# A change to a kernel

A Trainium2 kernel in Tile. Each change is traced through the code before it is run; then its result is given, and at the end why.

## The inputs

From the reference program:

~~~python
D_MODEL = 1024
BATCH = 1
SEQ = 1024
DEPTH = 2
N_MIXERS = 2
GDN_HEADS = 8
GDN_HEAD_DIM = 128
GDN_DIM = GDN_HEADS * GDN_HEAD_DIM
GDN_CONV = 4
GDN_CHUNK = 64
S5_DIM = D_MODEL
S5_GROUP = 16
S5_GROUPS = S5_DIM // S5_GROUP
S5_STATE = 64
S5_CHUNK = 128
XA_HEADS = 4
XA_HEAD_DIM = 128
XA_DIM = XA_HEADS * XA_HEAD_DIM
MEM_LEN = 256
D_FF = 4 * D_MODEL
MIX_DIM = GDN_DIM + XA_DIM
GDN_IN = 4 * GDN_DIM + 2 * GDN_HEADS + XA_DIM
S5_IN = S5_DIM + XA_DIM
DN_ALPHA = (2 * DEPTH) ** 0.25
DN_BETA = (8 * DEPTH) ** -0.25
LN_EPS = 1e-5
RMS_EPS = 1e-6
N_GDN_LAYERS = (DEPTH + N_MIXERS - 1) // N_MIXERS
N_S5_LAYERS = DEPTH // N_MIXERS
kernel_name = "hybrid_gdn_s5_memxattn_deepnorm"
~~~

The reference program's inputs, by name, type and shape:

~~~text
x: float32 [1, 1024, 1024]
mem: float32 [1, 256, 1024]
w_kv_mem: float32 [2, 1024, 1024]
w_o: float32 [2, 1536, 1024]
ln1_g: float32 [2, 1024]
ln1_b: float32 [2, 1024]
ln2_g: float32 [2, 1024]
ln2_b: float32 [2, 1024]
mlp_w1: float32 [2, 1024, 4096]
mlp_w2: float32 [2, 4096, 1024]
gdn_w_in: float32 [1, 1024, 4624]
gdn_conv_w: float32 [1, 4, 3072]
gdn_a_log: float32 [1, 8]
gdn_dt_bias: float32 [1, 8]
gdn_norm_g: float32 [1, 128]
s5_w_in: float32 [1, 1024, 1536]
s5_a_re: float32 [1, 64, 64]
s5_a_im: float32 [1, 64, 64]
s5_b_re: float32 [1, 64, 64, 16]
s5_b_im: float32 [1, 64, 64, 16]
s5_c_re: float32 [1, 64, 16, 64]
s5_c_im: float32 [1, 64, 16, 64]
s5_log_dt: float32 [1, 64]
s5_d: float32 [1, 1024]
s5_w_glu: float32 [1, 1024, 1024]
s5_b_glu: float32 [1, 1024]
~~~

## The kernel

This version passes the check below. Parts that the changes do not touch are left out, as marked.

~~~python
import math
from contextlib import ExitStack
import numpy as np
import concourse.bass as bass
import concourse.tile as tile
from concourse import mybir
from concourse.masks import make_identity
F32 = mybir.dt.float32
F32R = mybir.dt.float32r
AF = mybir.ActivationFunctionType
ALU = mybir.AluOpType
AX = mybir.AxisListType
P = 128
T = 1024
D = 1024
KT = D // P
HALF = 512
# ... lines 18 to 20 left out
def f32(ap):
    return ap.bitcast(F32)
class Trunk:
# ... lines 24 to 33 left out
        self.ps = ctx.enter_context(tc.tile_pool(name="ps", bufs=1, space=bass.MemoryType.PSUM))
# ... lines 35 to 46 left out
    def settle(self, first, last, reach=0.0, ahead=15.0, passes=1, margin=0.0, late=0.0, hold=1e3, stay=(0.0, 0.0), turn_=0.0):
        E = mybir.EngineType
# ... lines 49 to 53 left out
        before = set().union(*[uses(i) for i in traced[:k0]])
# ... lines 55 to 92 left out
        for x, i in enumerate(ins):
            new, big, shared = [], 1, i.engine in (E.DVE, E.Pool)
# ... lines 95 to 138 left out
        after, then = [[] for _ in ins], [[] for _ in ins]
# ... lines 140 to 144 left out
        held, next_ = {}, [[] for _ in ins]
# ... lines 146 to 156 left out
        sets = [{AF.Exp: 0, AF.Tanh: 0, AF.Sin: 1, AF.Gelu_apprx_tanh: 2, AF.Sigmoid: 3}.get(i.func) if i.opcode == "Activation" else None for i in ins]
# ... lines 158 to 161 left out
        for _ in range(passes):
# ... lines 163 to 178 left out
            for t in turn:
                held = sum(1 for nm in users if self.home[nm][:2] == t and nm in before)
# ... lines 181 to 183 left out
            def room(x):
# ... lines 185 to 193 left out
            ready, wait = [0.0] * n, [len(d | f) for d, f in zip(deps, follow)]
# ... lines 195 to 269 left out
    def price(self, i, big):
        E = mybir.EngineType
# ... lines 272 to 283 left out
        if i.engine == E.PE:
# ... lines 285 to 289 left out
            part = i.outs[0].bass_ap.ap[0][1] / P
# ... lines 291 to 296 left out
        if i.engine == E.Activation:
            bank = self.home.get(i.ins[0].bass_ap.tensor.name, "s")[0] == "ps"
# ... lines 299 to 315 left out
    def tile(self, tag, shape, dt=F32, nm="t"):
        self.uid += 1
        t = self.sp.tile(shape, dt, tag=tag, name=f"{nm}_{self.uid}", bufs=self.TAGS[tag])
        self.home[t.tensor.name] = "sp", tag, self.TAGS[tag]
        return t
    def psum(self, tag="mm", nm="ps", shape=(P, HALF)):
        self.uid += 1
        t = self.ps.tile(list(shape), F32, tag=tag, name=f"{nm}_{self.uid}", bufs=self.BANKS[tag])
        self.home[t.tensor.name] = "ps", tag, self.BANKS[tag]
        return t
    def load_raw(self, src, nm="raw"):
        r = self.tile("raw", [P, 1024], F32, nm)
        self.nc.sync.dma_start(r, src)
        return r
    def load_split(self, src, tag, nm):
        nc = self.nc
        r = self.load_raw(src, nm + "r")
        hi = self.tile(tag, [P, 1024], F32R, nm + "h")
        lo = self.tile(tag, [P, 1024], F32R, nm + "l")
        nc.scalar.copy(hi, r)
        nc.vector.tensor_tensor(lo, r, f32(hi), op=ALU.subtract)
        return hi, lo
    def load_split2(self, src, tag, nm):
        nc = self.nc
        r = self.load_raw(src, nm + "r")
        out = []
        for c in range(2):
            hi = self.tile(tag, [P, HALF], F32R, nm + "h")
            lo = self.tile(tag, [P, HALF], F32R, nm + "l")
            s = r[:, c * HALF:(c + 1) * HALF]
            nc.scalar.copy(hi, s)
            nc.vector.tensor_tensor(lo, s, f32(hi), op=ALU.subtract)
            out.append((hi, lo))
        return out
    def mm3(self, ps, a, b, start, stop, onto=False):
        mm = self.nc.tensor.matmul
        mm(ps, a[0], b[0], start=start, stop=False, skip_group_check=onto)
        mm(ps, a[0], b[1], start=False, stop=False, skip_group_check=onto)
        mm(ps, a[1], b[0], start=False, stop=stop, skip_group_check=onto)
    def new_xT(self):
        return [self.new_half(h) for h in range(2)]
    def new_half(self, h):
        return tuple(self.tile("xT", [P, KT, HALF], F32R, f"xT{p}{h}") for p in "hl")
    def proj_half(self, w, xT, h, nm, banks=("mm",)):
        self.proj += 1
        ps = self.psum(banks[self.proj % len(banks)], nm)
        for k in range(KT):
            t, c = (w[k // 4], k % 4) if isinstance(w, list) else (w, k)
            c = slice(c * P, (c + 1) * P)
            self.mm3(ps, (t[0][:, c], t[1][:, c]), (xT[h][0][:, k, :], xT[h][1][:, k, :]), k == 0, k == KT - 1)
        return ps
    def proj_fm(self, src, xT, evac, nm, banks=("mm",)):
# ... lines 368 to 412 left out
        t = self.tile("xT", [P, 4, 1024], dt, nm)
# ... lines 414 to 465 left out
        ps = self.psum("pa", "xt", (P, 4, P))
# ... lines 467 to 472 left out
        for hi, lo in outs:
# ... lines 474 to 479 left out
        hi, lo = xT[tau // 4]
# ... lines 481 to 489 left out
            t = [self.tile("w1", [P, 2, HALF], F32R, "xB") for _ in range(4)]
            return [t[0:2], t[2:4]]
        t = self.tile("xT", [P, 2, 4, HALF], F32R, "xB")
# ... lines 493 to 503 left out
        hi = self.tile(tag, [P, HALF], F32R, nm + "h")
        lo = self.tile(tag, [P, HALF], F32R, nm + "l")
        nc.scalar.copy(hi, s)
        nc.vector.tensor_tensor(lo, s, f32(hi), op=ALU.subtract)
# ... lines 508 to 510 left out
        o = self.tile("h4", [P, HALF], F32, "hid") if self.home[x.tensor.name][0] == "ps" else x
# ... lines 512 to 523 left out
            A11 = self.tile("h4", [P, HALF], F32, "hid")
# ... lines 525 to 533 left out
        p1 = self.tile("h3", [P, HALF], F32, "p1")
# ... lines 535 to 548 left out
    def mlp_weights(self, i, n, more):
# ... lines 550 to 560 left out
        A21, A22 = (self.tile("h4", [P, HALF], F32, "w1r") for _ in range(2))
        for c, o in enumerate((A21, A22)):
            self.nc.sync.dma_start(o, self.a["w1"][i, 2 * n + 1][:, c * HALF:(c + 1) * HALF])
        new = lambda nm: self.tile("h3", [P, HALF], F32, nm)
# ... lines 565 to 572 left out
        O = {}
# ... lines 574 to 581 left out
    def mlp_pair(self, n, O, B, ahead, held):
        nc = self.nc
        V = nc.vector
        new = lambda nm: self.tile("h3", [P, HALF], F32, nm)
        X = {1: "11", 2: "21", 3: "22", 4: "n4", 5: "t1", 6: "t2", 7: "t3"}
        go = lambda m, ps, start: self.block(ps, O[m], B[X[m]], start)
# ... lines 588 to 656 left out
    def mlp_first(self, i, B, ahead, side):
        held = []
        self.layer = i
        O = self.mlp_weights(i, 0, not ahead)
        for n in range(16):
            nxt = self.mlp_weights(i, n + 1, n + 1 >= 4) if n < 15 else None
            self.mlp_pair(n, O, B, ahead, held)
            O = nxt
# ... lines 665 to 668 left out
        self.sets = [("mm", "mm", "pi", "po"), ("pa", "pa", "pa", "sc")]
# ... lines 670 to 678 left out
    def mlp_round(self, i, r, pairs, xd, acc, side):
# ... lines 680 to 684 left out
        r1, r2, t2 = self.quad(F32, "wr"), [], []
        for j, n in enumerate(pairs):
            if j == 4:
                r1.append(self.tile("raw", [P, 1024], F32, "wr"))
            w2(n, 0, r1[j])
        def source(m, j, n):
# ... lines 691 to 693 left out
                r2.append(self.tile("w1" if j < 4 else "raw", [P, 1024], F32, "wr"))
                w2(n, 1, r2[j])
            if m == 6:
                sub(r1[j][:, L], r1[j][:, R], r1[j][:, L])
                t2.append(acc["t2"][:, j] if j < 4 else self.tile("h4", [P, HALF], F32, "t2"))
# ... lines 699 to 706 left out
        left = {1: 0, 2: 1, 3: 6, 4: 2, 5: 3, 6: 4, 7: 5}
        into = {1: 0, 6: 1, 2: 0, 7: 3, 5: 3, 4: 2, 3: 1}
        held, fresh = {}, {0, 1, 2, 3}
        if "t2" not in acc:
            acc["t2"] = self.tile("xT", [P, 4, HALF], F32, "t2")
        for at, m in enumerate((1, 2, 6, 5, 7, 3, 4)):
            own, onto = at % 2, m in (6, 7, 4, 3)
            if not onto:
                held[own] = [self.psum(t, f"q{m}") for t in self.sets[own]]
            bank = held[own]
            for j, n in enumerate(pairs):
                s = self.tile("h3", [P, HALF], F32, "hr")
# ... lines 719 to 731 left out
                    x = self.tile("h4", [P, HALF], F32, "xr")
# ... lines 733 to 738 left out
    def operand(self, s, nm):
        nc = self.nc
        hi = self.tile("h2", [P, HALF], F32R, nm + "h")
        lo = self.tile("h1", [P, HALF], F32R, nm + "l")
        nc.scalar.copy(hi, s)
        nc.vector.tensor_tensor(lo, s, f32(hi), op=ALU.subtract)
        return hi, lo
# ... lines 746 to 750 left out
            r = self.tile("raw", [P, 1024], F32, "hr")
# ... lines 752 to 756 left out
                    both = self.tile("w1", [P, 2, HALF], F32R, "hk")
                    hi, lo = both[:, 0], both[:, 1]
                else:
                    hi, lo = (self.tile(("h3", "h4")[x], [P, HALF], F32R, "hk") for x in range(2))
# ... lines 761 to 785 left out
        early = self.tile("h1", [P, 3 * P], F32, "early")
# ... lines 787 to 798 left out
        self.bd = self.tile("h4", [P, 8, 64], F32, "bd")
        self.iv = self.tile("h4", [P, HALF], F32, "iv")
        self.zi = self.tile("h4", [P, 8, 64], F32, "zi")
# ... lines 802 to 814 left out
    def load_xT(self, wba, wt, part):
        nc = self.nc
        rows = self.x_rows
        raw = [t[:, n, :] for t in rows for n in range(4)]
        wr = self.tile("raw", [P, 1024], F32, "wir")
# ... lines 820 to 825 left out
        first = {0: slice(0, 256), 1: slice(256, 512), 3: slice(512, 1024)}
# ... lines 827 to 838 left out
        xT = self.new_xT()
        w0 = [self.tile("w1", [P, 1024], F32R, "wi" + "hl"[n]) for n in range(2)]
# ... lines 841 to 873 left out
    def gdn_load_x(self):
        nc = self.nc
        wba = self.tile("h1", [P, KT * 16], F32, "wba")
        wt = self.tile("h1", [P, KT, 2, 16], F32R, "wbah")
        ba = self.tile("h1", [P, 8, 16], F32, "ba")
        pt = self.psum("pa", "bat", (P, 8, 32))
        pss = [self.psum(("po", "sc")[h], "ba") for h in range(2)]
        def part(h, xT, k):
            ps = pss[h]
            nc.tensor.matmul(ps[:32, :], wt[:, k].rearrange("p s c -> p (s c)"), xT[h][0][:, k, :], start=k == 0, stop=False)
            nc.tensor.matmul(ps[:16, :], wt[:, k, 0, :], xT[h][1][:, k, :], start=False, stop=k == KT - 1)
        xT, w0 = self.load_xT(wba, wt, part)
# ... lines 886 to 890 left out
            bt = self.tile("h1", [P, HALF], F32, "baT")
# ... lines 892 to 902 left out
    def gates(self, ba):
        nc = self.nc
        G = lambda n: self.small.pop().rearrange("p (t h) -> p t h", t=8)
# ... lines 906 to 917 left out
        tmp = self.tile("h1", [P, 4, 8, 8], F32, "tmp")
# ... lines 919 to 946 left out
        gs = self.tile("h1", [P, P], F32, "gcT")
        gr = self.tile("h1", [P, 2, 8, 4], F32, "gcr")
# ... lines 949 to 963 left out
    def conv_silu(self, m, xT, outs, tag, w=None):
# ... lines 965 to 967 left out
        def evac(h, ps):
            b = h * HALF
            nc.scalar.copy(cv[:, 3 + b:3 + b + HALF], ps)
            o = outs[h]
            w = self.cw[:, m, :]
            nc.scalar.activation(o, ps, AF.Copy, scale=w[:, 3:4])
            for j in range(3):
                nc.vector.scalar_tensor_tensor(o, cv[:, b + j:b + j + HALF], w[:, j:j + 1], o, op0=ALU.mult, op1=ALU.add)
            th = self.tile(tag, [P, HALF], F32, "th")
            nc.scalar.activation(th, o, AF.Tanh, scale=0.5)
            nc.vector.scalar_tensor_tensor(o, th, 1.0, o, op0=ALU.add, op1=ALU.mult)
# ... lines 979 to 991 left out
    def gdn_keys(self, h, xT, w=None):
# ... lines 993 to 1013 left out
        kd = self.tile("h1", [P, 4, P], F32, "kd")
# ... lines 1015 to 1021 left out
        n = self.tile("h1", [P, 4, P], F32, "NT")
# ... lines 1023 to 1037 left out
    def gdn_inverse_(self, h0):
        nc = self.nc
        V, G = nc.vector, nc.gpsimd
        X = self.tile("h5", [P, HALF], F32, "X1")
        Y = self.tile("h5", [P, HALF], F32, "X2")
# ... lines 1043 to 1064 left out
        T21 = Y[:, 64:128].rearrange("p (i c) -> p i c", i=8)
        V.tensor_tensor(wv, bc(T8[:, 1], 2), bc(Z, 1), op=ALU.mult)
        V.tensor_reduce(T21, wv, axis=AX.X, op=ALU.add)
# ... lines 1068 to 1109 left out
    def gdn_invert_tiles(self, h):
# ... lines 1111 to 1114 left out
        bank = lambda: self.psum("pi", "iv", (P, 8, 64))
        mm = lambda *a: nc.tensor.matmul(*a, start=True, stop=True)
        flat = lambda x: x.rearrange("p t c -> p (t c)")
        copy = (nc.scalar.copy, V.tensor_copy)
        nm = self.tile("h4", [P, HALF], F32, "nm")
# ... lines 1120 to 1123 left out
        for hf in range(2):
# ... lines 1125 to 1132 left out
        ps = bank()
# ... lines 1134 to 1142 left out
        ps, pt = bank(), self.psum("pa", "iv", (P, 8, 64))
# ... lines 1144 to 1148 left out
        TT = self.TT[h] = [self.tile("h3", [P, 4, P], F32, "iv") for _ in range(2)]
        V.tensor_copy(v0, ps[:, 0:4])
        for hf in range(2):
# ... lines 1152 to 1155 left out
        ps, pt = bank(), self.psum("pa", "iv", (P, 8, 64))
# ... lines 1157 to 1159 left out
        x = self.tile("h4", [P, 8, 64], F32, "x2")
# ... lines 1161 to 1163 left out
        ps = bank()
        for t in range(8):
            mm(ps[q[t % 2], t // 2], x[q[1], t], TT[t // 4][q[1], t % 4, q[1]])
        for hf in range(2):
# ... lines 1168 to 1182 left out
        d = self.tile("h2", [P, 4, P], F32, "Dq")
# ... lines 1184 to 1203 left out
    def gdn_gate(self, h, xT):
        nc = self.nc
        self.zs[h] = []
        def evac(hf, ps):
            th = self.tile("h2", [P, HALF], F32, "thz")
            nc.scalar.activation(th, ps, AF.Tanh, scale=0.5)
            zc = self.tile("h2", [P, HALF], F32, "zc")
            nc.scalar.copy(zc, ps)
            nc.vector.scalar_tensor_tensor(th, th, 1.0, zc, op0=ALU.add, op1=ALU.mult)
            self.zs[h].append(th)
        return self.proj_steps(self.a["w_in"][24 + h], xT, evac, "wz")
    def gdn_projections(self, h, xT):
# ... lines 1216 to 1221 left out
        self.qT[h] = [self.tile("h2", [P, HALF], F32, "qT") for _ in range(2)]
        self.qe[h] = []
        queries = self.conv_silu(h, xT, self.qT[h], "h2")
        for hf in range(2):
# ... lines 1226 to 1231 left out
        self.vT[h] = [self.tile("h2", [P, HALF], F32, "vT") for _ in range(2)]
        values = self.conv_silu(16 + h, xT, self.vT[h], "h2")
        gate = self.gdn_gate(h, xT)
        for hf in range(2):
# ... lines 1236 to 1242 left out
        for hf in range(2 * more):
# ... lines 1244 to 1246 left out
    def gdn_fill(self, h, xT, wait=0.0):
# ... lines 1248 to 1261 left out
    def gdn_recur(self, h):
# ... lines 1263 to 1267 left out
            kd = [self.tile("h3", [P, 4, P], F32, "kdl") for _ in range(2)]
# ... lines 1269 to 1271 left out
        for hf in range(2):
            nc.sync.dma_start(kd[hf], self.kdd[h, hf])
        S = None
        for hf in range(2):
            po = self.psum("po", "po", (P, 4, P))
            for t in range(4):
# ... lines 1278 to 1281 left out
                else:
# ... lines 1283 to 1286 left out
                    nc.tensor.matmul(po[:, t, :], qe[hf][:, t * P:(t + 1) * P], S, start=True, stop=False)
                    yield
                pe = self.psum("sc", "pe", (P, P))
# ... lines 1290 to 1292 left out
                yield
                if tt < 7:
                    pS = self.psum("sc", "pS", (P, P))
# ... lines 1296 to 1301 left out
                nc.tensor.matmul(po[:, t, :], at[:, tt, :], e, start=S is None, stop=True)
# ... lines 1303 to 1305 left out
                if t < 3:
                    yield
            so = self.sso[:, 4 * hf:4 * hf + 4, h]
            on = self.tile("h3", [P, 4, P], F32, "on")
            nc.scalar.copy(on, po)
# ... lines 1311 to 1317 left out
            yield
    def gdn_out_last(self):
        nc = self.nc
        while self.outs:
            h, hf, on = self.outs.pop()
            pt = self.psum("pi", "ot", (P, 4, P))
            for t in range(4):
                nc.tensor.transpose(pt[:, t, :], on[:, t, :], self.ident)
            oT = self.tile("h3", [P, 8, 64], F32, "oT")
            nc.vector.scalar_tensor_tensor(oT.rearrange("p s n -> p n s"), pt.rearrange("p t (n s) -> p (t n) s", s=8), self.ng,
                                           self.zs[h][hf].rearrange("p (n s) -> p n s", s=8), op0=ALU.mult, op1=ALU.mult)
            nc.sync.dma_start(self.cat[h * P:(h + 1) * P].rearrange("d (s n) -> d s n", s=8)[:, :, 64 * hf:64 * hf + 64], oT)
    def mem_kv(self, i, kv, front):
        nc = self.nc
        mh, ml = [], []
        for c in range(2):
            r = self.load_raw(self.a["memT"][:, c * 1024:(c + 1) * 1024], "mem")
            for q in range(2):
# ... lines 1336 to 1339 left out
                else:
                    hi = self.tile("h5" if front else "h2", [P, 2, 256], F32R, "memh")
                    lo = self.tile("h5" if front else "h2", [P, 2, 256], F32R, "meml")
                nc.scalar.copy(hi.rearrange("p k m -> p (k m)"), s)
                nc.vector.tensor_tensor(lo.rearrange("p k m -> p (k m)"), s, f32(hi.rearrange("p k m -> p (k m)")), op=ALU.subtract)
                mh.append(hi)
                ml.append(lo)
        q4 = self.quad(F32R, "kv")
        kh, kl = (x.rearrange("p (h m) -> p h m", h=4) for x in q4[0:2])
        vh, vl = (x.rearrange("p (m d) -> p m d", m=2) for x in q4[2:4])
        kv.extend((kh, kl, vh, vl))
        for h in range(4):
            two = not front and h % 2 == 0
            w = self.load_split2(self.a["wk"][i, h], "h3", "wk") if two else [self.load_split(self.a["wk"][i, h], "w1", "wk")]
            ps = self.psum("mm", "mk")
            for k in range(KT):
                v, c = (w[k // 4], k % 4) if two else (w[0], k)
                c = slice(c * P, (c + 1) * P)
                self.mm3(ps[:, :256], (v[0][:, c], v[1][:, c]), (mh[k // 2][:, k % 2, :], ml[k // 2][:, k % 2, :]), k == 0, k == KT - 1)
            nc.scalar.copy(kh[:, h, :], ps[:, :256])
            nc.vector.tensor_tensor(kl[:, h, :], ps[:, :256], f32(kh[:, h, :]), op=ALU.subtract)
            yield
        pv = [self.psum(b, "mv") for b in (("pi", "sc") if front else ("po", "sc"))]
        for c in range(4):
            w = self.load_split(self.a["wv"][i, c], "w1", "wv")
            for m in range(2):
                for j in range(2):
                    k = 2 * c + j
                    s, t = slice(j * HALF, (j + 1) * HALF), slice(m * P, (m + 1) * P)
                    self.mm3(pv[m], (mh[c][:, j, t], ml[c][:, j, t]), (w[0][:, s], w[1][:, s]), k == 0, k == KT - 1)
            if c == 3:
                for m in range(2):
                    nc.scalar.copy(vh[:, m, :], pv[m])
                    nc.vector.tensor_tensor(vl[:, m, :], pv[m], f32(vh[:, m, :]), op=ALU.subtract)
            yield
    def attend_q(self, src, xT, tags):
        nc = self.nc
        w = self.load_split(src, "w1", "wq")
        for hf in range(2):
            ps = self.proj_half(w, xT, hf, "wq")
# ... lines 1380 to 1386 left out
            nc.vector.tensor_tensor(lo, ps, f32(hi), op=ALU.subtract)
            yield hi, lo
    def attend_s(self, q, kv, h, tags, banks):
        nc = self.nc
        kh, kl = kv[:2]
        scale = P ** -0.5
        pp = []
        for c in range(2):
            ps = self.psum(banks[c], "sc", (P, 2, 256))
            for j in range(2):
                t = slice((2 * c + j) * P, (2 * c + j + 1) * P)
                self.mm3(ps[:, j, :], (q[0][:, t], q[1][:, t]), (kh[:, h, :], kl[:, h, :]), True, True)
            mx = self.tile("st", [P, 6], F32, "mx")
            nc.vector.tensor_reduce(mx[:, 0:2], ps, axis=AX.X, op=ALU.max)
            nc.vector.tensor_scalar(mx[:, 0:2], mx[:, 0:2], -scale, None, op0=ALU.mult)
            p = self.tile(tags[2], [P, 2, 256], F32, "p")
            for j in range(2):
                nc.scalar.activation(p[:, j, :], ps[:, j, :], AF.Exp, bias=mx[:, j:j + 1], scale=scale, accum_out=mx[:, 2 + j:3 + j])
            nc.vector.reciprocal(mx[:, 4:6], mx[:, 2:4])
            for j in range(2):
# ... lines 1407 to 1417 stand in the diff
            lo = self.tile(tags[4], [P, HALF], F32R, "pTl")
            nc.scalar.copy(hi, ps)
            nc.vector.tensor_tensor(lo, ps, f32(hi), op=ALU.subtract)
            pt.append((hi, lo))
        return pt
    def attend_v(self, pt, kv, h, hf, permute):
        vh, vl = kv[2:]
        ps = self.psum("mm", "pv")
        d = slice(h * P, (h + 1) * P)
        for m in range(2):
            self.mm3(ps, (vh[:, m, d], vl[:, m, d]), pt[m], m == 0, m == 1)
        self.keep_rows(8 + h, hf, ps, permute)
    def keep_rows(self, k, hf, ps, permute):
        nc = self.nc
        o = self.tile("h3", [P, 8, 64], F32, "ct")
        rows = self.cat[k * P:(k + 1) * P]
        if permute:
            nc.scalar.copy(o.rearrange("p s n -> p n s"), ps.rearrange("p (n s) -> p n s", s=8))
            nc.sync.dma_start(rows.rearrange("d (s n) -> d s n", s=8)[:, :, 64 * hf:64 * hf + 64], o)
        else:
            of = o.rearrange("p s n -> p (s n)")
            nc.scalar.copy(of, ps)
            nc.sync.dma_start(rows[:, hf * HALF:(hf + 1) * HALF], of)
    def out_proj(self, i, y, done, early):
        nc = self.nc
        tags = iter(["h2"] * 9 + ["h3"] * 7 + ["h4"] * 2)
        wk, hk = [], [[], [], []]
        def part(src, hi, lo, tag):
            r = self.tile(tag, [P, HALF], F32, "or")
            nc.sync.dma_start(r, src)
            nc.scalar.copy(hi, r)
            nc.vector.tensor_tensor(lo, r, f32(hi), op=ALU.subtract)
        def weights(j):
            wk.append([])
            for c in range(2):
                wk[j].append([self.tile(next(tags), [P, HALF], F32R, "ow") for _ in range(2)])
                part(self.a["w_o"][i, 5 + j][:, c * HALF:(c + 1) * HALF], *wk[j][c], "h3")
        def row(j, h, hi, lo, tag):
            hk[j].append((hi, lo))
            part(self.cat[(5 + j) * P:(6 + j) * P, h * HALF:(h + 1) * HALF], hi, lo, tag)
        for took in self.out_seven(i, y, early):
            if took == "early":
                ch = self.tile("xT", [P, 6, HALF], F32R, "oc")
                weights(0)
                for j in range(2):
                    row(j, 0, ch[:, 2 * j], ch[:, 2 * j + 1], "h3")
            elif took == "late":
                weights(1)
                weights(2)
                row(2, 0, ch[:, 4], ch[:, 5], "h3")
            else:
                yield took
        for j in range(3):
            row(j, 1, *[self.tile(next(tags), [P, HALF], F32R, "oc") for _ in range(2)], "raw")
        for tau in range(8):
            yield from self.acc_steps(tau, hk, wk, self.adder(y[tau]), ("pi", "po", "sc"))
            done(tau)
    def out_seven(self, i, y, early):
        nc = self.nc
        V = nc.vector
        tt = lambda o, x, z, op: V.tensor_tensor(o, x, z, op=op)
        A_, S_ = ALU.add, ALU.subtract
        pairs = (8, 9), (10, 11), (0, 1), (2, 3)
        sets = [("mm", "mm", "pa", "pa")] * 2 if early else [("mm", "mm", "pi", "po"), ("pa", "pa", "pa", "sc")]
        w = self.a["w_o"][i]
        row = lambda k: self.cat[k * P:(k + 1) * P]
        L, R = slice(0, HALF), slice(HALF, 2 * HALF)
# ... lines 1485 to 1487 left out
                o.append(self.tile("xT", [P, 8, HALF], F32, "os"))
# ... lines 1489 to 1493 left out
        def sources(m, j):
            if j == 4:
                out = []
                for src, c in ((row(4), m in (4, 8)), (w[4], m in (3, 8))):
                    out.append(self.tile("h3", [P, HALF], F32, "o4"))
                    nc.sync.dma_start(out[-1], src[:, (L, R)[c]])
                return out
            aL, bL, aR, bR, rL, qL, rR, qR = (x[h][:, 4 * p + j] for x in (ab, rq) for h in range(2) for p in range(2))
            if m == 6:
                if j % 2 == 0:
                    spare.append([self.tile("w1", [P, 2, HALF], F32, "os") for _ in range(2)])
                s1, t2 = (x[:, j % 2] for x in spare[j // 2])
                tt(s1, aR, bR, A_)
                tt(rL, rR, rL, S_)
                tt(aR, aL, aR, S_)
                tt(t2, qR, rL, S_)
                tt(aL, s1, aL, S_)
            elif spare:
                s1, t2 = (x[:, j % 2] for x in spare[j // 2])
            if m == 7:
                tt(rR, qR, rR, S_)
                tt(bL, bL, aL, S_)
            if m == 4:
                tt(t2, qL, t2, S_)
            return {1: lambda: (aL, rL), 2: lambda: (bL, qL), 6: lambda: (aL, t2), 5: lambda: (s1, rL), 7: lambda: (aR, rR),
                    3: lambda: (bL, qR), 4: lambda: (bR, t2)}[m]()
        def operand(s, tag, nm):
            if isinstance(tag, str):
                t = self.tile(tag, [P, 2, HALF], F32R, nm)
                hi, lo = t[:, 0], t[:, 1]
            else:
                hi, lo = (self.tile(t, [P, HALF], F32R, nm) for t in tag)
            nc.scalar.copy(hi, s)
            tt(lo, s, f32(hi), S_)
            return hi, lo
        chain = {1: 0, 6: 0, 7: 0, 4: 0, 2: 1, 5: 1, 3: 1, 8: 0, 0: 1}
        into = {1: 0, 6: 1, 2: 0, 7: 3, 5: 3, 4: 2, 3: 1, 8: 3, 0: 0}
        held, fresh = {}, {0, 1, 2, 3}
        for m in (2, 1, 6, 7, 4, 5, 3, 8, 0):
            onto = m in (6, 7, 4, 3)
            if not onto:
                held[chain[m]] = [self.psum(t, f"o{m}") for t in sets[chain[m]]]
            bank = held[chain[m]]
            items = {0: (4,), 8: (4,), 3: range(5), 4: range(5)}.get(m, range(4))
            for j in items:
                left, right = sources(m, j)
# ... lines 1540 to 1564 left out
        self.yd = d("yd", [8, 8, P, P])
# ... lines 1566 to 1585 left out
    def s5_compact(self):
        nc = self.nc
        V, G = nc.vector, nc.gpsimd
        a = self.a
        sg = self.const("sg", [P, 1])
        G.memset(sg, 1.0)
        G.memset(sg[0:64], -1.0)
        self.sg = sg
# ... lines 1594 to 1599 left out
        tt = lambda o, x, y, op: V.tensor_tensor(o, x, y, op=op)
        M, A_, S_ = ALU.mult, ALU.add, ALU.subtract
# ... lines 1602 to 1637 left out
    def s5_phases(self):
# ... lines 1639 to 1641 left out
        M, A_, S_ = ALU.mult, ALU.add, ALU.subtract
# ... lines 1643 to 1650 left out
        room = self.tile("h5", [P, HALF], F32, "ph")
# ... lines 1652 to 1688 left out
    def combine(self, x, y, pr, pi, b, nm, tag="h5"):
# ... lines 1690 to 1692 left out
        gs = slice(4 * b, 4 * b + 4)
        xb, yb = (z[:, gs, :].unsqueeze(2).to_broadcast([P, 4, n, 16]) for z in (x, y))
        pr, pi = (z.rearrange("p d g -> p g d").unsqueeze(3).to_broadcast([P, 4, n, 16]) for z in (pr, pi))
        eng.tensor_tensor(o, xb, pr, op=ALU.mult)
        eng.tensor_tensor(w, yb, pi, op=ALU.mult)
        eng.tensor_tensor(o, o, w, op=ALU.add)
        return o
    def s5_coeffs(self, m):
        nc = self.nc
        V = nc.vector
        M, A_, S_ = ALU.mult, ALU.add, ALU.subtract
        tt = lambda o, x, y, op: V.tensor_tensor(o, x, y, op=op)
# ... lines 1705 to 1716 left out
        tt(co[:, 0], co[:, 0], x[:, 2], A_)
        tt(co[:, 1], x[:, 1], fr, M)
        tt(x[:, 2], x[:, 0], fi, M)
        tt(co[:, 1], co[:, 1], x[:, 2], S_)
        yield co
    def s5_mats(self, m, co, banks):
# ... lines 1723 to 1725 left out
        gl = [slice(4 * b, 4 * b + 4) for b in range(2)]
        h1 = []
        for b in range(2):
            h1.append(self.combine(co[:, 2], co[:, 3], re[:, 0:8, gl[b]], im[:, 0:8, gl[b]], b, "H1"))
            nc.gpsimd.dma_start(self.h1d[m, :, gl[b], 0:8], h1[b])
        dd = [self.dd(2 * m + b) for b in range(2)]
        pz = self.psum(banks[0], "pz", (P, 2, P))
        both = co.rearrange("p f g i -> p (f g i)")
        for b in range(2):
            for g in range(4):
                c = 16 * (4 * b + g)
                nc.tensor.matmul(pz[32 * g:32 * g + 32, b], both[:, c:c + 32], flat(h1[b][:, g]), start=True, stop=True)
# ... lines 1738 to 1743 left out
        for b in range(2):
# ... lines 1745 to 1747 left out
            pg = self.psum(banks[2 * b + 1], "pg", (P, 4, P))
# ... lines 1749 to 1753 left out
    def s5_u(self, m, xT):
        nc = self.nc
        u = self.s5t[:, T:2 * T] if m == 1 else self.s5t[:, 0:T]
        def evac(hf, ps):
            nc.scalar.copy(u.rearrange("p (s n) -> p s n", s=8)[:, 4 - 4 * hf:8 - 4 * hf], ps.rearrange("p (s n) -> p s n", s=4)[:, ::-1, :])
        w = self.load_split(self.a["w_in5"][m], "w1", "wu")
        evac(0, self.proj_half(w, xT, 0, "wu"))
        yield
        evac(1, self.proj_half(w, xT, 1, "wu"))
        nc.sync.dma_start(self.ud[m].rearrange("s c n -> c s n"), u.rearrange("p (s n) -> p s n", s=8))
        yield
# ... lines 1765 to 1768 left out
    def s5_driving(self, m):
        out = []
        for b in range(2):
            gs = slice(4 * b, 4 * b + 4)
            G1 = self.s5_load("G1", "h1", self.g1d[m, :, gs])
            c, q = (2 * m + b) % 8, m // 4
            tabs = []
            for x in range(2):
                t = self.tile("h2", [P, 4, P], F32, "tab")
# ... lines 1778 to 1782 left out
    def s5_reading(self, m):
        M0 = self.last_local if m == 7 else self.s5_local(m, self.s5t[:, T:2 * T])
        H = [self.s5_load("H1", "h2" if m == 7 else "h1", self.h1d[m, :, 4 * b:4 * b + 4, 1:9, :].rearrange("p g d o -> p g (d o)")) for b in range(2)]
# ... lines 1786 to 1791 left out
    def s5_drive(self, m, loads):
        nc = self.nc
        V = nc.vector
        M, A_ = ALU.mult, ALU.add
# ... lines 1796 to 1798 left out
        for b, (G1, tab) in enumerate(loads):
            g0 = 8 * m + 4 * b
            def swap(o, x):
                nc.scalar.copy(o[0:64], x[64:128])
                nc.scalar.copy(o[64:128], x[0:64])
            p1 = self.psum("pa", "p1", (P, 4, P))
            for g in range(4):
                nc.tensor.matmul(p1[:, g, :], G1[:, g], u[:, 4 * b + g, :], start=True, stop=True)
            r = self.tile("h1", [P, 4, P], F32, "r")
            t1 = self.tile("h3", [P, 4, P], F32, "t1")
            t2 = self.tile("h3", [P, 4, P], F32, "t2")
            swap(r, p1)
            V.tensor_tensor(t1, p1, tab[0], op=M)
            V.tensor_tensor(t2, r, tab[1], op=M)
            V.tensor_tensor(t1, t1, t2, op=A_)
            for g in range(4):
                V.tensor_tensor_scan(t2[:, g, :], self.r8[:, g0 + g:g0 + g + 1].to_broadcast([P, P]), t1[:, g, :], 0.0, M, A_)
            V.tensor_tensor(t1, t2, tab[1], op=M)
            V.tensor_tensor(r, t2, tab[0], op=M)
            swap(t2, t1)
            V.tensor_tensor(r, r, t2, op=A_)
            rs.append(r)
        return u, rs
    def s5_read(self, m, u, rs, M0, H):
        nc = self.nc
        for b, r in enumerate(rs):
            H1 = H[b]
            py = self.psum(("po", "pa")[b], "py", (P, 4, P))
            for g in range(4):
                nc.tensor.matmul(py[:, g, :], M0[:, 4 * b + g, :], u[:, 4 * b + g, :], start=True, stop=False)
                nc.tensor.matmul(py[:, g, 1:], H1[:, g], r[:, g, 0:P - 1], start=False, stop=True)
            zg = self.tile("h3", [P, 4, P], F32, "zg")
            nc.scalar.activation(zg, py, AF.Gelu_apprx_tanh)
            nc.sync.dma_start(self.yd[m].rearrange("s (o g) n -> (s o) g n", o=16)[:, 4 * b:4 * b + 4, :], zg)
    def dd(self, n):
        o = self.tile("S", [P, 16], F32, "dd")
        self.nc.vector.tensor_scalar(o, self.quads, self.dsk[:, n:n + 1], None, op0=ALU.mult)
# ... lines 1836 to 1885 stand in the diff
        def queries(h, hf):
            if hf == 0:
                q[h] = self.attend_q(self.a["w_in"][32 + h], xT, tags), []
            q[h][1].append(next(q[h][0]))
        def scores(h, hf):
            return self.attend_s(q[h][1][hf], kv, h, tags, banks[hf])
        queries(0, 0)
        queries(0, 1)
        p = [scores(0, 0)]
        for h in range(4):
# ... lines 1896 to 1901 left out
            ta = self.attend_t(p[0], tags)
# ... lines 1903 to 1906 left out
            tb = self.attend_t(p[1], tags)
            self.attend_v(ta, kv, h, 0, True)
            if h < 3:
                p = [scores(h + 1, 0)]
            else:
                self.take(last, 3.3)
# ... lines 1913 to 1919 stand in the diff
        banks = ("pi", "sc")
        kv = []
        mem = self.mem_kv(1, kv, True)
        def K(n):
            for _ in range(n):
                next(mem)
        def U(m, hf):
            if hf == 0:
                self.us[m % 2] = self.s5_u(m, xT)
            next(self.us[m % 2])
        def Q(h, hf):
            if hf == 0:
# ... lines 1932 to 1940 stand in the diff
            if m == 0:
                loads[0] = self.s5_driving(0)
            r[m] = self.s5_drive(m, loads.pop(m))
            if m < 7:
                loads[m + 1] = self.s5_driving(m + 1)
            r[m] += self.s5_reading(m)
        def read(m):
            self.s5_read(m, *r.pop(m))
        g = self.glu()
        G = lambda: next(g, None)
        self.last_local = self.s5_local(7, self.tile("scr", [P, 10 * P], F32, "ml")[:, :8 * P])
        todo = {"K": lambda: K(1), "D": drive, "R": read, "Q": Q, "S": S, "T": T, "V": V, "U": U, "G": G}
        for step in self.FRONT.split():
            todo[step[0]](*[int(c) for c in step[1:]])
    def run(self):
        nc = self.nc
        a = self.a
        d = lambda n, shape: self.dp.tile(shape, F32, tag=n, name=n)
        self.dsk = self.const("dsk", [P, 16])
        self.quads = self.const("quads", [P, 16])
        self.busy_start()
        self.gdn_consts()
        self.s5_scratch()
        self.wsum = d("wsum", [2, 4, 2, P, T])
        self.cat = d("cat0", [1536, T])
        xT, w0 = self.gdn_load_x()
        self.kTs = self.quad(F32, "kT")
        self.TT, self.qT, self.qe, self.vT, self.zs, self.outs = {}, {}, {}, {}, {}, []
        for h in range(2):
            for _ in self.gdn_keys(h, xT, (w0, None)[h]):
                pass
# ... lines 1972 to 1974 left out
        kv = []
        for _ in self.mem_kv(0, kv, False):
            pass
        tags = ("h4", "h3", "h2", "h2", "h2")
        fill = self.gdn_fill(0, xT, 30.0)
        self.memory_heads(xT, kv, tags, fill)
# ... lines 1981 to 1990 left out
        y = self.rows(x)
# ... lines 1992 to 1999 left out
        for _ in steps:
            pass
        self.cat = d("cat1", [1536, T])
        def u_front(xT):
            self.s5t = self.tile("xT", [P, 4 * T], F32, "s5t")
            self.us = [self.s5_u(m, xT) for m in range(2)]
            for u in self.us:
                next(u)
                yield
        xT = self.mlp_block(0, B, ahead, self.x1, self.s5_side, self.x2, u_front)
# ... lines 2010 to 2012 left out
        y = self.rows(self.x2)
        steps, B, ahead = self.block_end(1, y, self.x3)
        for _ in steps:
            pass
        self.mlp_block(1, B, ahead, self.x3, None, a["out"].rearrange("(n s) d -> s n d", s=8), None)
        self.settle(self.begin, self.nc.cur_bb.bb.instructions[-1], reach=40.0, ahead=1e9, margin=0.2, late=0.7, stay=(0.7, 4.0), turn_=0.04)
    def busy_start(self):
        nc = self.nc
        self.x_rows = [self.tile("xT", [P, 4, 1024], F32, "x") for _ in range(2)]
        ones = [self.x_rows[0][:, 1, :P], self.tile("h2", [P, P], F32, "ws")]
        for o in ones:
            nc.vector.memset(o, 1.0)
        ps = self.psum("mm", "ws", (P, P))
# ... lines 2026 to 2028 left out
    def rows(self, src):
        tags = iter(["h1"] * 7 + ["h5"] * 5 + ["h4"] * 4)
        y = [[self.tile(next(tags), [P, HALF], F32, "y") for c in range(2)] for tau in range(8)]
        for tau in range(8):
            for c in range(2):
                self.nc.sync.dma_start(y[tau][c], src[tau][:, c * HALF:(c + 1) * HALF])
        return y
    def block_end(self, i, y, xd):
        V = self.nc.vector
        B, ahead = {}, []
        def done(tau):
            if tau == 0:
                self.gb1 = self.load_gb(self.a["ln1_g"][i:i + 1], self.a["ln1_b"][i:i + 1])
            if tau in (0, 4):
                for m in (("11", "21"), ("22", "t1", "t2", "t3"))[tau // 4]:
# ... lines 2044 to 2051 left out
            pa, pc = (self.flipped(x) for x in y[tau])
            if tau < 4:
                for m, x, o in (("11", pa, y[tau][0]), ("21", pc, y[tau][1])):
# ... lines 2055 to 2060 left out
            t1, t2 = (as4(w[:, n * HALF:(n + 1) * HALF]) for n in range(2))
            V.tensor_tensor(t1, pa, a, op=ALU.subtract)
            fill("t1", t1)
            V.tensor_tensor(t2, pc, t1, op=ALU.subtract)
            fill("t2", t2)
            fill("22", pc)
            V.tensor_tensor(a, t2, a, op=ALU.subtract)
            fill("t3", a)
            V.tensor_tensor(c, c, t2, op=ALU.subtract)
            if tau == 7:
                self.mlp_ahead(i, 3, B, ahead)
                B["n4"] = self.x_parts("w1")
# ... lines 2073 to 2075 left out
    def mlp_block(self, i, B, ahead, xd, side, out, more):
        new = []
        def done(y, tau):
            if tau == 0:
                self.gb2 = self.load_gb(self.a["ln2_g"][i:i + 1], self.a["ln2_b"][i:i + 1])
                if more:
                    new.extend(self.new_xT())
# ... lines 2083 to 2091 left out
            if more and tau == 7:
                self.last_x(y, new, more(new))
            elif more and tau < 6:
                self.transpose_x(y[tau], tau, new)
        self.mlp_first(i, B, ahead, side)
        self.mlp_second(i, xd, done, side)
        return new
    def s5_side(self, fb, banks=None):
# ... lines 2100 to 2104 left out
        elif fb <= 4:
# ... lines 2106 to 2110 left out
        if 5 <= fb <= 12:
            co = next(self.coeffs.pop(fb - 5))
            self.s5_mats(fb - 5, co, banks)
def tiles(w):
    n = w.shape[1] // 128
    return np.ascontiguousarray(w.reshape(8, 128, n, 128).transpose(2, 1, 0, 3).reshape(n, 128, 1024))
def layouts(x):
# ... lines 2118 to 2121 left out
    o["memT"] = c(x["mem"][0].T.reshape(8, 128, 256).transpose(1, 0, 2).reshape(128, 2048))
    o["wk"] = np.stack([tiles(x["w_kv_mem"][i][:, :512]) for i in range(2)])
    o["wv"] = c(x["w_kv_mem"][:, :, 512:].reshape(2, 4, 2, 128, 512).transpose(0, 1, 3, 2, 4).reshape(2, 4, 128, 1024))
    for n in ("ln1_g", "ln1_b", "ln2_g", "ln2_b"):
        o[n] = c(x[n])
    o["w1"] = np.stack([tiles(x["mlp_w1"][i]) for i in range(2)])
    o["w2"] = c(x["mlp_w2"].reshape(2, 32, 128, 1024))
    w = x["gdn_w_in"][0]
    o["w_in"] = tiles(np.concatenate([w[:, :4096], w[:, 4112:]], 1))
    o["wba"] = c(w[:, 4096:4112].reshape(8, 128, 16).transpose(1, 0, 2).reshape(128, 128))
    o["cw"] = c(x["gdn_conv_w"][0].reshape(4, 24, 128).transpose(2, 1, 0))
    o["al"] = c(x["gdn_a_log"].reshape(1, 8))
    o["dtb"] = c(x["gdn_dt_bias"].reshape(1, 8))
    o["ng"] = c(x["gdn_norm_g"].reshape(128, 1))
    swap = np.arange(1024).reshape(8, 8, 16).transpose(0, 2, 1).reshape(1024)
    w = x["s5_w_in"][0]
    o["w_in5"] = tiles(np.concatenate([w[:, :1024][:, swap], w[:, 1024:]], 1))
# ... lines 2139 to 2141 left out
    o["ldt"] = c(x["s5_log_dt"].reshape(1, 64))
    halves = lambda a: c(np.concatenate([a[:, :32], a[:, 32:]], 0))
    o["aim_t"] = halves(aim)
    o["ldt_t"] = c(x["s5_log_dt"].reshape(2, 32))
    b = [x[f"s5_b_{r}"][0].transpose(1, 0, 2) for r in ("re", "im")]
    o["b1"], o["b2"] = c(np.concatenate(b, 0)), c(np.concatenate(b[::-1], 0))
    d = [x[f"s5_c_{r}"][0].transpose(2, 0, 1) for r in ("re", "im")]
    o["c1"], o["c2"] = c(np.concatenate(d, 0)), c(np.concatenate(d[::-1], 0))
# ... lines 2150 to 2156 stand in the diff
    return o
_OUT = [T, D]
def kernel(**inputs):
    import concourse.bacc as _bacc
    from concourse.bass_utils import run_bass_kernel_spmd as _run
    nc = _bacc.Bacc("TRN2", target_bir_lowering=False, num_devices=1)
# ... lines 2163 to 2171 left out
    return r.results[0]["out_0_dram"].reshape(1, T, D)
~~~

## The check

Each version is built for the chip and then run in the instruction-level simulator with its race detector on. The run must end, and the outputs must be finite and agree with the reference within bounds. A version can fail by a data race, a semaphore race, a deadlock, NaN or inf, wrong values, a read of memory that it has not written, or a refusal by the build. The simulator fills memory that was never written with NaN and refuses most reads of bytes that still belong to an earlier tile. Tile gives a tile its slot at its first write; tiles of one tag take their slots in the order in which the code first writes them, while other ready work may be reordered; a deadlock over slots is found when the kernel is built.

## Change 1, to the kernel above

~~~diff
--- before.py
+++ after.py
@@ -1407,11 +1407,11 @@
                 nc.vector.tensor_scalar(p[:, j, :], p[:, j, :], mx[:, 4 + j:5 + j], None, op0=ALU.mult)
             pp.append(p)
         return pp
-    def attend_t(self, pp, tags):
+    def attend_t(self, pp, tags, banks=("po", "sc")):
         nc = self.nc
         pt = []
         for m in range(2):
-            ps = self.psum(("po", "sc")[m], "pT")
+            ps = self.psum(banks[m], "pT")
             for t in range(4):
                 nc.tensor.transpose(ps[:, t * P:(t + 1) * P], pp[t // 2][:, t % 2, m * P:(m + 1) * P], self.ident)
             hi = self.tile(tags[3], [P, HALF], F32R, "pTh")
@@ -1836,50 +1836,107 @@
         return o
     def glu(self):
         nc = self.nc
+        tt = nc.vector.tensor_tensor
+        A_, S_ = ALU.add, ALU.subtract
         bg = self.const("bglu", [P, 8])
         nc.sync.dma_start(bg, self.a["bglu"])
-        ws = [self.load_split(self.a["w_glu"][m], "w1", "wg") for m in range(2)]
-        zT = self.new_xT()
-        def rows(h, ks):
-            for k in ks:
-                r = self.tile("h2", [P, 4, P], F32, "zg")
-                nc.sync.dma_start(r, self.yd[k].rearrange("s c n -> c s n")[:, 4 * h:4 * h + 4])
-                r = r.rearrange("p s n -> p (s n)")
-                nc.scalar.copy(zT[h][0][:, k, :], r)
-                nc.vector.tensor_tensor(zT[h][1][:, k, :], r, f32(zT[h][0][:, k, :]), op=ALU.subtract)
-        for h in range(2):
-            rows(h, range(KT - 2))
-        for k in range(KT - 2, KT):
+        w, z, room = [], [], []
+        def load(t, rows, get):
+            for k in rows:
+                get(t[:, k], k)
+        def weights(c):
+            return lambda o, k: nc.sync.dma_start(o, self.a["w_glu"][k][:, c * HALF:(c + 1) * HALF])
+        def gated(h):
+            return lambda o, k: nc.sync.dma_start(o.rearrange("p (s n) -> p s n", s=4), self.yd[k].rearrange("s c n -> c s n")[:, 4 * h:4 * h + 4])
+        new = lambda nm: self.tile("xT", [P, KT, HALF], F32, nm)
+        w.append(new("gw"))
+        z.append(new("gz"))
+        for k in range(4):
+            load(w[0], (k,), weights(1))
+            load(z[0], (k,), gated(0))
+        yield
+        w.append(new("gw"))
+        z.append(new("gz"))
+        for k in range(4):
+            load(w[1], (k, 4 + k), weights(0))
+            load(z[1], (k,), gated(1))
+        for k in (4, 5, 6, 7):
             for h in range(2):
-                rows(h, (k,))
+                load(z[h], (k,), gated(h))
+            load(w[0], (k,), weights(1))
         yield
-        def evac(m, hf, ps):
-            sg = self.tile("h3", [P, HALF], F32, "sig")
-            nc.scalar.activation(sg, ps, AF.Sigmoid, bias=bg[:, m:m + 1])
-            z = self.tile("h4", [P, HALF], F32, "zz")
-            nc.vector.tensor_tensor(z, f32(zT[hf][0][:, m, :]), f32(zT[hf][1][:, m, :]), op=ALU.add)
-            nc.vector.tensor_tensor(sg, sg, z, op=ALU.mult)
-            nc.sync.dma_start(self.cat[m * P:(m + 1) * P, hf * HALF:(hf + 1) * HALF], sg)
-        def part(w, ps, hf, ks):
-            for k in ks:
-                c = slice(k * P, (k + 1) * P)
-                self.mm3(ps, (w[0][:, c], w[1][:, c]), (zT[hf][0][:, k, :], zT[hf][1][:, k, :]), k == 0, k == KT - 1)
-        first = [(m, hf) for hf in range(2) for m in range(2)]
-        pss = []
-        for n, (m, hf) in enumerate(first):
-            pss.append(self.psum(("pa", "pa", "pa", "pi")[n], "wg"))
-            part(ws[m], pss[-1], hf, range(KT - 2))
-            if n < 2:
+        def sources(m, j):
+            aL, aR, bL, bR = (w[c][:, 4 * p + j] for p in range(2) for c in range(2))
+            rL, rR, qL, qR = (z[c][:, 4 * p + j] for p in range(2) for c in range(2))
+            if m == 5:
+                if j % 2 == 0:
+                    room.append([self.tile("w1", [P, 2, HALF], F32, "gs") for _ in range(2)])
+                s, t2 = (x[:, j % 2] for x in room[j // 2])
+                tt(s, aR, bR, op=A_)
+                tt(rL, rR, rL, op=S_)
+            elif room:
+                s, t2 = (x[:, j % 2] for x in room[j // 2])
+            if m == 6:
+                tt(t2, qR, rL, op=S_)
+                tt(aR, aL, aR, op=S_)
+                tt(aL, s, aL, op=S_)
+            if m == 3:
+                tt(s, bL, aL, op=S_)
+            if m == 7:
+                tt(rL, qR, rR, op=S_)
+            if m == 4:
+                tt(t2, qL, t2, op=S_)
+            return {1: lambda: (aL, rL), 5: lambda: (s, rL), 6: lambda: (aL, t2), 3: lambda: (s, qR),
+                    7: lambda: (aR, rL), 4: lambda: (bR, t2), 2: lambda: (bL, qL)}[m]()
+        def operand(s, tag, nm):
+            if isinstance(tag, str):
+                t = self.tile(tag, [P, 2, HALF], F32R, nm)
+                hi, lo = t[:, 0], t[:, 1]
+            else:
+                hi, lo = (self.tile(t, [P, HALF], F32R, nm) for t in tag)
+            nc.scalar.copy(hi, s)
+            tt(lo, s, f32(hi), op=S_)
+            return hi, lo
+        keep = {0: ["h2"] * 4, 1: ["h1"] * 3 + ["h4"], 3: ["h1"] * 4}
+        o = {}
+        def gate(q, t, x):
+            m, h = t + 4 * (q < 2), q % 2
+            if q == 2:
+                o[q, t] = self.tile("h3", [P, HALF], F32, "sig")
+                y = self.tile("h3", [P, HALF], F32, "zz")
+                gated(0)(y, t)
+            else:
+                y = z[h][:, m]
+            nc.scalar.activation(o[q, t], x, AF.Sigmoid, bias=bg[:, m:m + 1])
+            tt(o[q, t], o[q, t], y, op=ALU.mult)
+            nc.sync.dma_start(self.cat[m * P:(m + 1) * P, h * HALF:(h + 1) * HALF], o[q, t])
+        sets = ("pa", "pa", "pa", "sc"), ("mm", "mm", "pi", "po")
+        held = {}
+        for m in (1, 5, 6, 3, 7, 4, 2):
+            own, onto = int(m in (5, 3, 2)), m in (6, 7, 4, 3)
+            if not onto:
+                held[own] = [self.psum(t, f"g{m}") for t in sets[own]]
+            bank = held[own]
+            for j in range(4):
+                left, right = sources(m, j)
+                a = operand(left, "raw", "gk")
+                b = operand(right, ("h2", "h2"), "gx")
+                for t in range(4):
+                    c = slice(t * P, (t + 1) * P)
+                    self.mm3(bank[t], (a[0][:, c], a[1][:, c]), b, j == 0 and not onto, j == 3, onto)
+                    if j < 3:
+                        continue
+                    if m in (1, 5, 6):
+                        q = {1: 0, 5: 3, 6: 1}[m]
+                        o[q, t] = self.tile(keep[q][t], [P, HALF], F32, "go")
+                        nc.scalar.copy(o[q, t], bank[t])
+                    elif m == 4:
+                        gate(2, t, bank[t])
+                    else:
+                        q = {3: 1, 7: 3, 2: 0}[m]
+                        tt(o[q, t], bank[t], o[q, t], op=A_)
+                        gate(q, t, o[q, t])
                 yield
-        for (m, hf), ps in sorted(zip(first, pss), key=lambda x: x[0]):
-            part(ws[m], ps, hf, range(KT - 2, KT))
-            evac(m, hf, ps)
-        yield
-        for m in range(2, 8):
-            w = (self.load_split2(self.a["w_glu"][m], "h2", "wg") if m == 2 else self.load_split(self.a["w_glu"][m], "w1", "wg"))
-            for h in range(2):
-                evac(m, h, self.proj_half(w, zT, h, "wg"))
-            yield
     def memory_heads(self, xT, kv, tags, last):
         q = {}
         banks = ("pi", "pa"), ("pa", "pa")
@@ -1913,7 +1970,7 @@
             self.attend_v(tb, kv, h, 1, True)
             if h < 3:
                 p.append(scores(h + 1, 1))
-    FRONT = "K K D0 K K U20 U21 R0 D1 K K U30 U31 R1 D2 K K Q00 U40 U41 R2 D3 Q01 S00 U50 U51 R3 D4 T00 V00 S01 Q10 U60 U61 R4 D5 Q11 T01 V01 S10 U70 U71 R5 D6 T10 V10 Q20 S11 Q30 R6 D7 Q21 Q31 T11 V11 S20 R7 S21 T20 G V20 G T21 V21 S30 S31 G T30 T31 V30 V31 G G G G G G G"
+    FRONT = "K K D0 K K U20 U21 R0 D1 K K U30 U31 R1 D2 K K Q00 U40 U41 R2 D3 Q01 S00 U50 U51 R3 D4 T00 V00 S01 Q10 U60 U61 R4 D5 Q11 T01 V01 S10 U70 U71 R5 D6 T10 V10 Q20 S11 Q30 R6 D7 Q21 G Q31 G T11 V11 S20 R7 S21 G T20 V20 G T21 V21 S30 G S31 T30 G T31 V30 V31 G G G G G G G G G G G G G G G G G G G G G G G G"
     def s5_front(self, xT):
         tags = ("h4", "h4", "h5", "h4", "h5")
         q, p, t, r, loads = {}, {}, {}, {}, {}
@@ -1932,9 +1989,9 @@
                 q[h] = self.attend_q(self.a["w_in5"][8 + h], xT, ("gb",) if h == 3 else tags), []
             q[h][1].append(next(q[h][0]))
         def S(h, hf):
-            p[hf] = self.attend_s(q[h][1][hf], kv, h, tags, ("mm", "mm") if h == 3 and hf else banks)
+            p[hf] = self.attend_s(q[h][1][hf], kv, h, tags, ("pi", "mm") if h == 3 or h == 2 and hf else banks)
         def T(h, hf):
-            t[hf] = self.attend_t(p[hf], tags)
+            t[hf] = self.attend_t(p[hf], tags, ("po", "mm") if h > 1 else ("po", "sc"))
         def V(h, hf):
             self.attend_v(t[hf], kv, h, hf, False)
         def drive(m):
@@ -2150,7 +2207,7 @@
     o["dskT"] = np.zeros((4, 32, 16), np.float32)
     o["dskT"][:, :16] = x["s5_d"].reshape(16, 4, 16).transpose(1, 2, 0)
     o["dskT"] = o["dskT"].reshape(128, 16)
-    o["w_glu"] = tiles(x["s5_w_glu"][0][swap][:, swap])
+    o["w_glu"] = c(x["s5_w_glu"][0][swap][:, swap].reshape(8, 128, 1024))
     o["bglu"] = c(x["s5_b_glu"][0][swap].reshape(8, 128).T)
     w = x["w_o"]
     o["w_o"] = c(np.stack([w[0], np.concatenate([w[1][:1024][swap], w[1][1024:]])]).reshape(2, 12, 128, 1024))
~~~

### Trace

1. Hunks in order.
   - `attend_t` takes `banks`, default `("po", "sc")`; it picks the PSUM tags of the two transposes.
   - `glu` is rewritten: four `xT` tiles `[P, 8, HALF]` F32 (`w[0..1]`, `z[0..1]`), loads from `w_glu` and `self.yd`, seven products over banks `pa,pa,pa,sc` and `mm,mm,pi,po`, operands in `raw` and `h2`, scratch in `w1`, kept sums in `h2`, `h1`, `h4`, gate tiles in `h3`.
   - `FRONT` moves the first `G` steps earlier and adds many.
   - `S` and `T` in `s5_front` choose other banks for heads 2 and 3.
   - `w_glu` on the host becomes rows by 128, shape (8, 128, 1024).

2. Host layout. The old `tiles` gives [m][p][k][c] from row 128k+p, column 128m+c. The new form gives [k][p][column]. `weights(c)` loads `self.a["w_glu"][k][:, c * HALF:(c + 1) * HALF]`, so tile t of half c is output block 4c+t. The total shape stays (8, 128, 1024). Rows keep the `swap` order that `yd[k]` used before. Closed.

3. Is the algebra right? `w[0]` holds columns half 1 and `w[1]` half 0. With A11=aL, A12=bL, A21=aR, A22=bR and B11=rL, B12=rR, B21=qL, B22=qR:
   - m=1: A11·B11.
   - m=5: `s`=A21+A22, `rL`=B12−B11.
   - m=6: `t2`=B22−T1, `aR`=A11−A21, `aL`=S1−A11.
   - m=3: `s`=A12−S2, times qR.
   - m=7: `aR` times `rL`=B22−B12.
   - m=4: A22 times B21−T2.
   - m=2: A12·B21.

   Chain 0 sums P1, P6, P7, P4, with P4 already negated, and ends as C21, block t, half 0. `gate(2, ...)` gives m=t, h=0. Chain 1 gives P5+P3; adding U2 gives C12, with m=4+t, h=1. At m=7, U3+P5 gives C22, with m=t, h=1. At m=2, P2+P1 gives C11, with m=4+t, h=0. All four agree.

4. Does `gate` multiply by an overwritten z? Only `rL` (`z[0][:, 0:4]`) is overwritten. q=2 needs exactly those rows and reloads them by `gated(0)(y, t)` into an `h3` tile. The others read qR, rR and qL, which no line writes after the load. Closed.

5. Accumulation. m=1 starts each bank with `start` true at j=0, and m=6, 7 and 4 use `start` false. The PSUM page of the Trainium skill says a matmul without `first_mm` adds where the bit is set, and that ScalarE reads do not change the bits. Each `[P, HALF]` F32 tile fills one 2 KiB bank, so no other group's start clears it. Four banks at j=0, two middle trips and j=3 hold four independent sums. `tt(o, bank[t], o, ...)` has one PSUM input. `nc.scalar.copy(hi, s)` writes SBUF. Legal.

6. Can the held banks block attention? By hand over `FRONT`:
   - The third `G`, after `S21`, starts m=1 and takes `pa` three times and `sc`.
   - After it come T20, T21, T30, T31 on `po`/`mm`, S30 and S31 on `pi`/`mm`, and V on `mm`.
   - S21 itself uses `("pi","mm")`.
   - `yield` stands in the j loop, so `G` 3, 4, 5, 6 are m=1 with j=0..3.
   - `G` 7 starts m=5 on `mm,mm,pi,po` and stands after `V31`.

   No attention step wants a bank that a live chain holds. Two load steps and 28 product steps make 30, and 6 + 24 calls cover them. Closed.

7. The `xT` slots. The first `G` follows Q30 and Q21, so half 0 of the old xT has had its last reader (Q30). The second `G` follows Q31, the last reader of half 1. Two tiles each time match the two halves freed. `BANKS` and `TAGS` are left out, so exact slot counts are not formed. No wait is seen that points at a later step.

8. Who writes `yd` before each load? The only writer is `s5_read(m)`: `nc.sync.dma_start(self.yd[m]..., zg)`, run by step `Rm`. The new order reads `R6 D7 Q21 G Q31 G T11 V11 S20 R7`.
   - First `G`: runs to the first `yield`, with `gated(0)` for k=0..3. R0 to R3 are earlier. Sound.
   - Second `G`: resumes with `gated(1)` for k=0..3, sound. Then, with no `yield` between, `for k in (4, 5, 6, 7):` loads `z[h]` by `gated(h)`.
   - k=4, 5, 6 have R4, R5, R6 before them.
   - k=7 reads `self.yd[7]` for h=0 and h=1. R7 comes three more steps later, after T11, V11 and S20.

   Does the generator perhaps stop earlier? `g = self.glu()` runs nothing by itself, and each `G` is one `next`. The second call ends only at the `yield` after the k loop. So both loads of `yd[7]` are traced before its write.

9. Could dependency tracking repair this? It follows traced order. A read traced before the write becomes a write-after-read edge, so R7's store is made to wait for the two loads. It does not make the loads wait for the store. `yd` has one tile of tag `"yd"`, `[8, 8, P, P]`, and `yd[7]` has no other writer in the printed code. In the version before, the single `G` that loads rows stood after R7, which closed this.

10. Where the bytes go. `z[0][:, 7]` and `z[1][:, 7]` are qL and qR at j=3. They enter m=6 (`t2 = qR - rL`), 3, 7, 4 and 2, and the gates of block 7. Unwritten DRAM holds NaN in this simulator, so nothing finite hides the fault.

11. Weighing. Algebra, banks, slots as far as visible, and host layout hold. The read of `yd[7]` before any write is fixed by traced order and met on every schedule. It comes before any arithmetic on it. The forecast is a read of never-written memory, with NaN in the products as its other face.

Verdict before the run: it reads memory that it has not written, or goes out of bounds (chance of passing: 4 in 100).

### Result

The version produced NaN or inf.

~~~text
NonfiniteError: yd_124 has 65536 nan elements, 100%
~~~

## Trying a fix

Step 8 found this fault. The message's 65536 NaN elements in `yd_124` are one half of `yd[7]`, 4 · 128 · 128, all unwritten. The repair must trace both row-7 loads after `R7`; the third `G` does so without altering the step count.

~~~diff
--- before.py
+++ after.py
@@ -1862,8 +1862,11 @@
             load(z[1], (k,), gated(1))
         for k in (4, 5, 6, 7):
-            for h in range(2):
-                load(z[h], (k,), gated(h))
+            if k < 7:
+                for h in range(2):
+                    load(z[h], (k,), gated(h))
             load(w[0], (k,), weights(1))
         yield
+        for h in range(2):
+            load(z[h], (7,), gated(h))
         def sources(m, j):
             aL, aR, bL, bR = (w[c][:, 4 * p + j] for p in range(2) for c in range(2))
~~~

The third `G` follows `R7`, so both loads of `yd[7]` wait for its two stores. Row 7 of either `z` is first used by product 6 at `j` 3, well after that call. No tile, slot or `yield` is added, and 30 calls still meet 30 steps. What remains is a second fault hidden by this one. Chance of passing: 85 in 100.

The patched version passed the check.

The pass confirms that tracing both `yd[7]` loads after `R7` cures the fault; no slot deadlock appeared, though the patched version was not run on a chip. It gives up only the chance to issue those two loads before `R7`. The forecast says "Row 7 of either `z` is first used by product 6"; that holds for `z[1]`, but `z[0][:, 7]` is first used as `qL` at `m == 4`.

## Why change 1 failed

The deciding rule is the code's traced order plus the check's NaN fill: a load traced before the only printed store to its row cannot wait for that store. Earlier, `FRONT` put the first `G`, with every row load, behind `R7`. A chip would be harmed too: the loads would take whatever DRAM held, and those values feed the products and gates of `glu`.

The trace in hindsight. The trace reached the real cause; the check reported it as NaN. Step 11 expected that face in the products, while the message names `yd` itself, the source of the load. Steps 8 and 9 decided it.

One count is false. Step 8 says "R7 comes three more steps later"; three steps lie between, so `R7` is the fourth after that `G`.

The slots in step 7 rested on left-out `BANKS` and `TAGS`. The patched version keeps the tiles, products and banks, so its pass settles those doubts for it: a deadlock over slots is found when the kernel is built.

To carry over. When a generator's steps are interleaved by a schedule string, list for each `next` everything that it reads up to its `yield` and that another step writes, and check that the writes whose values it needs are traced earlier.
